# A change to a kernel

A Trainium2 kernel in raw Bass. Each change is traced through the code before it is run; then its result is given, and at the end why.

## The inputs

From the reference program:

~~~python
D_MODEL = 1024
BATCH = 1
SEQ = 256
DEPTH = 1
N_HEADS_ATTN = 8
HEAD_DIM = 64
ATTN_WIDTH = N_HEADS_ATTN * HEAD_DIM
IDX_HEADS = 8
IDX_DIM = 32
TOPK_MAX = 256
Q_BLOCK = 128
CONV_WIDTH = D_MODEL - ATTN_WIDTH
CONV_GROUPS = 8
CONV_K = 3
MIX_WIDTH = ATTN_WIDTH + CONV_WIDTH
ROPE_THETA = 500000.0
ROPE_DIM = HEAD_DIM // 4
D_FF = ((-(-8 * D_MODEL // 3)) + 255) // 256 * 256
DEEPNORM_ALPHA = (2.0 * DEPTH) ** 0.25
DEEPNORM_BETA = (8.0 * DEPTH) ** -0.25
EPS = 1e-5
NEG_INF = -1e30
IN_SPLITS = (ATTN_WIDTH, HEAD_DIM, HEAD_DIM, IDX_HEADS * IDX_DIM, IDX_DIM, IDX_HEADS,
             CONV_WIDTH, CONV_WIDTH, CONV_WIDTH)
IN_COLS = sum(IN_SPLITS)
DEPTH_2 = 2
N_MIXERS = 4
N_PER_MIXER = tuple((DEPTH_2 - m + N_MIXERS - 1) // N_MIXERS for m in range(N_MIXERS))
PLE_DIM = 256
ROPE_THETA_2 = 10000.0
EPS_2 = 1e-6
D_FF_2 = (-((-8 * D_MODEL) // 3) + 255) // 256 * 256
GLA_HEADS = 4
GLA_DK = D_MODEL // 2
GLA_DV = D_MODEL
GLA_HK = GLA_DK // GLA_HEADS
def setup_inputs(seed=0):
    out = dict(first_inputs(seed))
    for name, value in second_inputs(seed + 1).items():
        if name != "x":
            out[name + "_2"] = value
    return out
def setup_inputs(seed=0):
    import zlib
    import numpy as np
    out = dict(_drawn_inputs(seed))
    spreads = {}
    factors = {'ple_norm_2': 5.684,
     'gla_b_gate_f_2': 8.0,
     'gla_b_gate_b_2': 8.0,
     'diff_g_q_2': 3.644,
     'diff_g_k_2': 3.703,
     'diff_lam_q1_2': 2.864,
     'diff_lam_k1_2': 5.567,
     'diff_lam_k2_2': 6.176,
     'diff_g_sub_2': 2.796}
    for name, (base, spread) in spreads.items():
        noise = np.random.default_rng([zlib.crc32(name.encode()), seed]).standard_normal(out[name].shape)
        drawn = base * np.exp(spread * noise) if base else spread * noise
        out[name] = jnp.asarray(drawn.astype(out[name].dtype))
    for name, factor in factors.items():
        out[name] = (out[name] * factor).astype(out[name].dtype)
    return out
~~~

## The kernel

This version passes the check below. Parts that the changes do not touch are left out, as marked.

~~~python
from contextlib import ExitStack
import numpy as np
import concourse.bass as bass
from concourse import mybir
F32 = mybir.dt.float32
F32R = mybir.dt.float32r
ALU = mybir.AluOpType
ACT = mybir.ActivationFunctionType
AX = mybir.AxisListType.X
P = 128
T = 256
D = 1024
KT = D // P
# ... lines 14 to 40 left out
    at, n = {}, 0
    for name, k in rows:
        at[name] = n
# ... lines 44 to 80 left out
class Phase:
    def __init__(self, name, n, cols, tiles, dmas, by="split", loop=False, ahead=True, ring=True,
                 slot=None):
        self.name, self.n, self.cols, self.tiles, self.dmas = name, n, cols, tiles, dmas
        self.by, self.split, self.loop, self.ahead, self.ring = by, by == "split", loop, ahead, ring
        self.slot = slot
def plan():
    ffn = lambda k: [Phase(f"gate_up{k}", FT // 2, SLAB, 4, 2, loop=True), Phase(f"down{k}", KT, F, 1, 2, loop=True)]
    ple = lambda k: [Phase(f"ple_proj{k}", 1, 2048, 8, 1), Phase(f"ple_gate{k}", 2, SLAB, 4, 1)]
    ada = lambda i: Phase(f"ada{i}", 1, SLAB, 0, 1, by="mod", ahead=False, ring=False, slot=i % 2)
    direct = lambda name, slot: Phase(name, 1, SLAB, 4, 1, by="direct", ahead=False, slot=slot)
    phases = [
        ada(0), ada(1), ada(2), ada(3),
        Phase("in_kv", 1, 8 * KV, 0, 1, by="kv", ahead=False, ring=False, slot=0),
        Phase("in_q", 1, SLAB, 4, 1, by="direct", ahead=False, ring=False, slot=1), direct("in_gc", 0), direct("in_hc", 1), direct("in_gb", 0),
        Phase("out0", 2, SLAB, 4, 1, ring=False, slot=1), *ffn(0),
        Phase("gla_q", 1, SLAB, 4, 1), Phase("gla_z", 1, 8 * 3 * RANK, 0, 2, by="pe"),
        Phase("gla_k", 1, SLAB, 4, 1), Phase("gla_v", 2, SLAB, 2, 1), Phase("gla_r", 2, SLAB, 4, 1),
        Phase("out1", 2, SLAB, 4, 1), *ffn(1), *ple(1),
        Phase("diff_q", 2, SLAB, 4, 1), Phase("diff_k", 2, SLAB, 4, 1), Phase("diff_v", 2, SLAB, 2, 1),
        Phase("out2", 2, SLAB, 4, 1), *ffn(2), *ple(2),
# ... lines 102 to 123 left out
    for n, ph in enumerate(phases):
        ph.next = next((q for q in phases[n + 1:] if q.split), None) if ph.ahead else None
    return phases
PHASES = plan()
PH = {ph.name: ph for ph in PHASES}
class At:
    def __init__(self, i, it=None, b=None):
        self.i, self.it, self.b = i, it, b
        self.parity = i % 2 if it is None else (1 + b) % 2
    def of(self, values):
        if self.it is None:
            return values[self.i]
        step = values[3 + self.b] - values[1 + self.b]
        return self.it * step + values[1 + self.b]
    def lin(self, base, per):
        return base + self.i * per if self.it is None else self.it * (2 * per) + (base + (1 + self.b) * per)
def rounds(eng, ph, body):
    pairs = (ph.n - 2) // 2 if ph.loop else 0
    if not pairs:
        for i in range(ph.n):
            body(At(i))
        return
    body(At(0))
    with eng.Fori(0, pairs) as it:
        for b in range(2):
            body(At(it * 2 + (1 + b), it, b))
    for i in range(1 + 2 * pairs, ph.n):
        body(At(i))
# ... lines 152 to 154 left out
class Steps:
    def __init__(self, eng, own):
        self.eng, self.own, self.n = eng, own, {}
    def seen(self, sem, k=1):
        self.n[sem.name] = self.n.get(sem.name, 0) + k
    def next(self, sem, k=1):
        self.seen(sem, k)
        self.eng.wait_ge(sem, self.n[sem.name])
    def again(self, sem=None, less=0):
        sem = sem or self.own
        wait(self.eng, sem, self.n.get(sem.name, 0) - less)
    def did(self, ins, sem=None):
        sem = sem or self.own
        self.seen(sem)
        ins.then_inc(sem, 1)
    def link(self, ins, sem=None):
        self.did(ins, sem)
        self.again(sem)
# ... lines 173 to 186 left out
def build(nc, a, out):
    ctx = ExitStack()
    with ctx:
# ... lines 190 to 225 left out
        sq_sum = sb("sq_sum", T)
# ... lines 227 to 229 left out
        U = place["acthi"]
# ... lines 231 to 239 left out
        sq, pp = sb("sq", 2048, at=U), sb("pp", 2048, at=U + 4096)
# ... lines 241 to 282 left out
        G = [ctx.enter_context(nc.psum_tensor(f"gemm{i}", [P, 512], F32)) for i in range(4)]
        X = [ctx.enter_context(nc.psum_tensor(f"aux{i}", [P, 512], F32)) for i in range(4)]
        def sem(name):
            return ctx.enter_context(nc.semaphore(name))
# ... lines 287 to 295 left out
        kv_in, q_in, late_const_in = [sem("kv_in0"), sem("kv_in1")], sem("q_in"), sem("late_const_in")
        out_in = [sem("out_in0"), sem("out_in1")]
        hi_ready, lo_ready = sem("hi_ready"), sem("lo_ready")
        dve_summed = sem("dve_summed")
        z_done = sem("z_done")
        tile_done = sem("tile_done")
        dve_read = sem("dve_read")
        act_step, dve_step, pool_step = sem("act_step"), sem("dve_step"), sem("pool_step")
        setup_t, c_ready_t, c_ready, p_in = sem("setup_t"), sem("c_ready_t"), sem("c_ready"), sem("p_in")
# ... lines 305 to 311 stand in the diff
        vt_done, spread, attn_ready, gated_ready = sem("vt_done"), sem("spread"), sem("attn_ready"), sem("gated_ready")
        inverted, norm_ready = sem("inverted"), sem("norm_ready")
        rope_src, rope_cos, rot_done, rot_read, roped = (
            sem("rope_src"), sem("rope_cos"), sem("rot_done"), sem("rot_read"), sem("roped"))
        v_src, gc_ready, idx_done, relu_done, idx_acc = (
            sem("v_src"), sem("gc_ready"), sem("idx_done"), sem("relu_done"), sem("idx_acc"))
        mixed_ready, mod_done, mod_read = sem("mixed_ready"), sem("mod_done"), sem("mod_read")
        score_done, score_read, max_ready, exp_done, prob_ready = (
            sem("score_done"), sem("score_read"), sem("max_ready"), sem("exp_done"), sem("prob_ready"))
# ... lines 321 to 345 left out
        def tl(buf, t, n=1, w=T):
            if isinstance(t, int):
                return buf[:, t * w:(t + n) * w]
            return buf[:, bass.ds(t * w, n * w)]
# ... lines 350 to 398 left out
        sources = {
            "in_gc": columns(w_in, C_GC), "in_hc": columns(w_in, C_HC), "in_gb": columns(w_in, C_GB),
            "gate_up0": gate_up(a["w_gate"][0], 0, a["w_up"][0], 0), "down0": down(a["w_down"][0]),
            "gla_z": z_slab,
            "gla_q": columns(gla_in, 0), "gla_k": columns(gla_in, 512), "gla_v": columns(gla_in, 1024),
            "gla_r": columns(gla_in, 2048), "out1": columns(a["gla_w_out_2"][0], 0),
            "diff_q": columns(diff_in, 0), "diff_k": columns(diff_in, 1024), "diff_v": columns(diff_in, 2048),
            "out2": columns(a["diff_w_out_2"][0], 0),
        }
        for k in (1, 2):
            f_in, w_p = a["ffn_w_in_2"][k - 1], a["ple_w_proj_2"][k - 1]
            sources[f"gate_up{k}"] = gate_up(f_in, 0, f_in, F)
            sources[f"down{k}"] = down(a["ffn_w_out_2"][k - 1])
            sources[f"ple_proj{k}"] = lambda i, slot, w_p=w_p: [(flat(slot, 2, D), kmaj(w_p, 0, D))]
            sources[f"ple_gate{k}"] = columns(a["ple_w_gate_2"][k - 1], 0)
        def bank_of(ph, at, t):
            if ph.tiles == 2:
                return G[2 * at.parity + t], 512
# ... lines 417 to 423 stand in the diff
            first = isinstance(at.i, int) and at.i == 0
            if first and ph.name in WIDE:
                each = (4, 0, 0, 0)
            elif first and ph.name in ("ple_gate1", "ple_gate2"):
                each = (1, 0, 0, 0) if act else (0, 0, 0, 0)
            elif ph.name in EVICT_FIRST:
                each = (2, 0, 0, 0) if act else (1, 0, 0, 0)
            else:
                each = {1: (4,), 2: (2, 2), 4: (2, 2, 0, 0), 8: (4,) + 7 * (0,)}[ph.tiles]
            done = DONE_BEFORE.get(ph.name, 0) if first else 0
            return range(max(done, sum(each[:t])), sum(each[:t + 1]))
        def quarter_between(ph, at, t, act=False):
            if ph.name not in EVICT_FIRST or (at.i == 0 and ph.name in WIDE):
# ... lines 437 to 440 left out
        def follow(ph, at):
            if at.it is not None:
                return ph, At(at.i + 1, at.it, at.b + 1)
            if at.i + 1 < ph.n:
                return ph, At(at.i + 1)
            return (ph.next, At(0)) if ph.next else None
        FIRST_RES = {"out0": 5, "down0": 5 + KT, "out1": 5 + 2 * KT + 8, "out2": 5 + 4 * KT + 8}
# ... lines 448 to 450 left out
        def _(sp):
# ... lines 452 to 477 left out
            behind = {("ada0", 0): [lambda: load_ada(0), lambda: load_ada(1), load_x, lambda: load_kv(0), lambda: load_ada(2), lambda: load_ada(3),
# ... lines 479 to 482 left out
                      ("gate_up0", 0): parts(24, 25),
                      **{("gate_up0", i): parts(23 + i) for i in range(3, 9)}, ("gla_z", 0): [load_gates]}
            for ph in PHASES:
# ... lines 486 to 502 left out
                if ph.name == "gate_up0":
                    for i in range(ph.n):
                        load(At(i))
# ... lines 506 to 516 left out
        def _(pool):
# ... lines 518 to 545 left out
                        pool.tensor_tensor(tl(prod, j), tl(sg, j), tl(ut, j), ALU.mult).then_inc(prod_done, 1)
                        if not (isinstance(t, int) and t == 0):
                            wait(pool, acthi_ready, n)
                            pool.tensor_tensor(tl(actlo, t - 1), tl(prod, 1 - j), tl(acthi, t - 1).bitcast(F32),
                                               ALU.subtract).then_inc(actlo_ready, 1)
                rounds(pool, ph, body)
                wait(pool, acthi_ready, n0 + FT)
                pool.tensor_tensor(tl(actlo, FT - 1), tl(prod, 1), tl(acthi, FT - 1).bitcast(F32),
                                   ALU.subtract).then_inc(actlo_ready, 1)
# ... lines 555 to 568 stand in the diff
                if isinstance(m, int) and m == 0:
                    pool.tensor_copy(sq_sum[:, :], src).then_inc(sq_added, 1)
                else:
                    last = isinstance(m, int) and m == KT - 1
                    pool.tensor_tensor(sq_sum[:, :], sq_sum[:, :], src, ALU.add).then_inc(
                        squares_summed if last else sq_added, 1)
            def sum_squares_early(name):
                n, a0, ph = me.n.get(sq_ready.name, 0), me.n.get(sq_added.name, 0), PH[name]
                def body(at):
                    for t in range(ph.tiles):
                        m = at.lin(t, ph.tiles)
                        pool.wait_ge(sq_ready, m + (n + 1))
                        add_square(m, a0, dsq, t % 2 if ph.tiles > 1 else at.parity)
                rounds(pool, ph, body)
                me.seen(sq_ready, KT)
                me.seen(sq_added, KT - 1)
                me.seen(squares_summed)
            def ple(k):
                a0 = me.n.get(sq_added.name, 0)
                def square(m):
                    me.next(sq_ready)
# ... lines 590 to 599 left out
                me.seen(ple_sig)
# ... lines 601 to 603 left out
                if k == 1:
                    me.seen(sq_added, KT - 1)
                    me.seen(squares_summed)
            def layer_sums(name):
                n = me.n.get(ln_sq_ready.name, 0)
                for t in range(1, KT - 1):
                    pool.wait_ge(dve_read, FIRST_RES[name] + t + 1)
                    me.again()
                    me.did(pool.tensor_tensor(mean[:, :], tl(res, 0) if t == 1 else mean[:, :], tl(res, t), ALU.add))
                    pool.wait_ge(ln_sq_ready, n + t + 1)
                    ins = pool.tensor_tensor(sq_sum[:, :], tl(ln_sq, 0) if t == 1 else sq_sum[:, :], tl(ln_sq, t), ALU.add)
                    me.did(ins, sums_ready if t == KT - 2 else None)
                me.seen(ln_sq_ready, KT)
            layer_sums("out0")
            ffn(0)
            pool.wait_ge(tile_done, PH["down0"].tile0)
# ... lines 620 to 627 stand in the diff
                edge = 0 if d == 0 else CH - 1
                me.did(pool.memset(v3(seg[d][:, :], 16)[:, :, edge:edge + 1], 0.0), seg_ready)
            for d in range(2):
                pool.wait_ge(grow_ready, 2 * d + 2)
                me.did(pool.tensor_tensor(g_ke[d][:, :], g_k[:, :], g_ke[d][:, :], ALU.mult), ke_ready)
            for h in range(GH):
                pool.wait_ge(go_read, h + 1)
                pool.wait_ge(r_act, 2)
                me.did(pool.tensor_tensor(tl(g_r, 2 * h, 2), tl(g_o, 2 * h, 2), tl(g_r, 2 * h, 2), ALU.mult), gated)
            skip_squares("gate_up1")
            sum_squares_early("out1")
# ... lines 639 to 648 left out
            skip_squares("gate_up2")
            sum_squares_early("out2")
# ... lines 651 to 654 left out
        def _(act):
# ... lines 656 to 667 left out
            me.seen(setup_t)
# ... lines 669 to 683 left out
            def ahead(ph, at, q):
                nxt = follow(ph, at)
                if nxt is None:
                    return
                if q == 0:
                    wait(act, tile_done, at.lin(ph.tile0, ph.tiles))
                split(*nxt, q)
            def high_and_square(m, o, a0, src, hi, slots, parity):
# ... lines 692 to 694 left out
                act.activation(tl(slots, parity), tl(res, m), ACT.Square).then_inc(sq_ready, 1)
            def scaled_high_and_square(m, gain, a0, hi, slots):
                act.activation(tl(hi, m), tl(res, m), ACT.Copy, scale=gain).then_inc(ohi_ready, 1)
                wait(act, sq_added, m + (a0 - 1))
                act.activation(tl(slots, m % 2), tl(res, m), ACT.Square).then_inc(sq_ready, 1)
            def next_seen(scaled=False):
                for sem_ in (ohi_ready, sq_ready) if scaled else (om_ready, ohi_ready, sq_ready):
                    me.seen(sem_, KT)
                me.seen(sq_added, KT - 1)
            def prep(order=range(KT), free=None, squares=False, then=None, hi=ohi):
                if free:
                    wait(act, tile_done, free)
                for t in order:
# ... lines 708 to 711 left out
                    if squares:
                        me.did(act.activation(tl(sq, t), tl(res, t), ACT.Square), sq_ready)
            def root(bank, n, scale, e, dst, done=stat_done, ready=sd_ready):
                me.next(done)
                me.link(act.activation(dst, bank[:, 0:n], ACT.Ln, bias=eps[:, e:e + 1], scale=scale))
                me.did(act.activation(dst, dst, ACT.Exp, scale=-0.5), ready)
            def roots(pairs, scale, e, done=stat_done, ready=sd_ready):
# ... lines 719 to 721 left out
                me.again()
                for bank, dst in pairs:
                    me.did(act.activation(dst, dst, ACT.Exp, scale=-0.5), ready)
            def squares(groups, src, buf):
                for g in groups:
                    me.next(mixed_ready, 2)
                    me.did(act.activation(tl(buf, 2 * g, 2), tl(src, 2 * g, 2), ACT.Square), sq_ready)
# ... lines 729 to 734 left out
            me.again(res_in)
# ... lines 736 to 740 left out
            def tile_square(freed):
                def after(at, t, tiles):
                    m = at.lin(t, tiles)
                    wait(act, dve_read, m + (freed + 1))
                    act.activation(tl(ln_sq, m), tl(res, m), ACT.Square, scale=D ** -0.5).then_inc(ln_sq_ready, 1)
                return after
# ... lines 747 to 753 left out
            def gemm(name, one=None, after=None):
                ph = PH[name]
                def body(at):
                    for t in range(ph.tiles):
                        for q in quarters(ph, at, t, act=True):
                            ahead(ph, at, q)
                        if one:
                            one(ph, at, t)
                        if after:
                            after(at, t)
                rounds(act, ph, body)
# ... lines 765 to 773 left out
            me.again(om_ready)
# ... lines 775 to 780 left out
            tok = v3(X[0][:, 0:144], 2)
            me.did(act.activation(v3(vtok[:, :], 2)[:, :, 0:HD], tok[:, :, 0:HD], ACT.Copy), v_src)
            me.did(act.activation(v3(vtok[:, :], 2)[:, :, HD:72], tok[:, :, HD:72], ACT.Copy,
# ... lines 784 to 794 left out
            for t in range(4):
                take("in_gc", t, tl(gc, t), gc_ready)
                for q in {0: (0, 1), 2: (2, 3)}.get(t, ()):
                    split(PH["out0"], At(0), q)
# ... lines 799 to 807 left out
            def group_squares(g, ready, n):
                act.wait_ge(ready, n)
                me.did(act.activation(tl(mix_sq, 2 * g, 2), tl(mixed, 2 * g, 2), ACT.Square), sq_ready)
# ... lines 811 to 824 left out
            def beside_head(i):
                if i == 5:
                    group_root(0, G[0])
                if i >= 4:
                    split(PH["out0"], At(1), i - 4)
# ... lines 830 to 859 left out
            gemm("out0", after=lambda at, t: square0(at, t, 4))
            def layer_norm(n, squares):
                if n == 0:
                    ahead(PH["gate_up0"], At(0), 0)
                me.next(mean_ready)
                me.did(act.activation(sq_sum[:, :], mean[:, :], ACT.Square), mean_squared)
                me.next(var_ready)
                me.link(act.activation(rstd[:, 0:T], rstd[:, 0:T], ACT.Ln))
# ... lines 868 to 877 left out
                if n == 0:
                    for q in range(1, 4):
                        ahead(PH["gate_up0"], At(0), q)
                    return
                scale_residual(1, squares)
            def scale_residual(n, squares):
                g, b = (fold[:, 16:24], fold[:, 24:32]) if n == 0 else (A("ln2_g", 0, 8), A("ln2_b", 0, 8))
                for t in range(KT + 1):
# ... lines 886 to 888 left out
                    if squares and t:
                        me.again(res_ready, less=int(t < KT))
                        me.did(act.activation(tl(sq, t - 1), tl(res, t - 1), ACT.Square), sq_ready)
            def ffn(k):
# ... lines 893 to 896 left out
                def after(at, t):
# ... lines 898 to 906 left out
                gemm(f"gate_up{k}", after=after)
# ... lines 908 to 916 left out
                gemm(f"down{k}", after=early if k else scaled_then_square)
# ... lines 918 to 922 left out
            def out_gemm(name, row):
                a0, ph = me.n.get(sq_added.name, 0), PH[name]
                def after(at, t):
                    m = 4 * at.i + t
                    act.wait_ge(dve_read, FIRST_RES[name] + m + 1)
                    scaled_high_and_square(m, B("norm_ffn_2", row + m), a0, ohi, dsq)
                    for q in quarter_between(ph, at, t, act=True):
                        ahead(ph, at, q)
                gemm(name, after=after)
                next_seen(scaled=True)
# ... lines 933 to 940 stand in the diff
                me.link(act.activation(g_b[d][:, :], g_la[d][:, :], ACT.Abs))
                me.link(act.activation(g_b[d][:, :], g_b[d][:, :], ACT.Exp, scale=-1.0))
                me.did(act.activation(g_b[d][:, :], g_b[d][:, :], ACT.Ln, bias=ones[:, 0:1]), lg_ready)
            def v_dst(buf):
                return lambda at, t: buf[:, t * D + at.i * 512:t * D + at.i * 512 + 512]
            v_scale = lambda t: rstd[:, T + t:T + t + 1]
            act.wait_ge(z_ready, 1)
            ph = PH["gla_v"]
# ... lines 949 to 959 left out
            gemm("gla_v", v_evac, gla_after)
            gemm("gla_r")
# ... lines 962 to 965 left out
            def gated_square(h):
                act.wait_ge(go_read, h + 1)
                me.did(act.activation(tl(g_sq, 2 * h, 2), tl(g_o, 2 * h, 2), ACT.Square), sq_ready)
# ... lines 969 to 989 left out
            out_gemm("out1", 0)
            def ple(k):
                gemm(f"ple_proj{k}", evac(lambda at, t: tl(pp, t), pp_ready))
# ... lines 993 to 997 left out
                def after(at, t):
# ... lines 999 to 1007 left out
                    for q in quarter_between(ph, at, t, act=True):
                        ahead(ph, at, q)
                a0, ph = me.n.get(sq_added.name, 0), PH[f"ple_gate{k}"]
                gemm(f"ple_gate{k}", after=after)
# ... lines 1012 to 1021 left out
            for base, name in ((0, "diff_q"), (4, "diff_k")):
                def after(at, t, base=base):
# ... lines 1024 to 1035 left out
                gemm(name, after=after)
            gemm("diff_v", evac(v_dst(d_v), v_ready, v_scale))
# ... lines 1038 to 1075 left out
            out_gemm("out2", KT)
# ... lines 1077 to 1086 left out
        def _(dve):
            me = Steps(dve, dve_step)
            def low(ph, at, q):
                slot, w = (ph.slot + at.parity) % 2, ph.cols // 4
                hslot = (ph.j0 + at.parity) % 2
                src = out_w[hslot] if ph.name == "out0" else raw[slot]
                dve.wait_ge(hi_ready, at.lin(4 * ph.j0 + q + 1, 4))
                dve.tensor_tensor(wlo[hslot][:, q * w:(q + 1) * w], src[:, q * w:(q + 1) * w],
                                  whi[hslot][:, q * w:(q + 1) * w].bitcast(F32), ALU.subtract).then_inc(lo_ready, 1)
            def gemm(name, one=None, after=None, unroll=False):
                ph = PH[name]
                def body(at):
                    for t in range(ph.tiles):
                        nxt = follow(ph, at)
                        if nxt is not None:
                            for q in quarters(ph, at, t):
                                low(*nxt, q)
                        if one:
                            wait(dve, tile_done, at.lin(ph.tile0 + t + 1, ph.tiles))
                            one(at, t, bank_of(ph, at, t)[0])
                        if after:
                            after(at, t)
                if unroll:
                    for i in range(ph.n):
                        body(At(i))
                else:
                    rounds(dve, ph, body)
            def low_between(ph, at, t):
                nxt = follow(ph, at)
                if nxt is not None:
                    for q in quarter_between(ph, at, t):
                        low(*nxt, q)
            def next_lows(name):
                for q in range(DONE_BEFORE[name]):
                    low(*follow(PH[name], At(0)), q)
# ... lines 1122 to 1125 left out
            def prep(make, order=range(KT), free=None, hi=ohi, lo=olo):
                if free:
                    wait(dve, tile_done, free)
                def rest(t):
                    me.next(ohi_ready)
                    me.did(low_part(t, tl(om, t), hi, lo), olo_ready)
# ... lines 1132 to 1138 left out
            def modulate(i):
# ... lines 1140 to 1142 left out
                for k in range(last + 1):
# ... lines 1144 to 1148 left out
                    else:
                        ins = dve.scalar_tensor_tensor(acc, w, c, acc, ALU.mult, ALU.add)
                    if k < last:
                        me.link(ins)
                me.did(ins, dve_summed)
            def modulate_part(n):
# ... lines 1155 to 1160 left out
                for j in range(2):
                    k = 2 * part_ + j
                    w, c = buf[:, 512 * j:512 * (j + 1)], c_act[:, k:k + 1]
                    if k == 0:
                        me.link(dve.tensor_scalar(acc, w, c, None, ALU.mult))
                    else:
                        me.link(dve.scalar_tensor_tensor(acc, w, c, acc, ALU.mult, ALU.add),
# ... lines 1168 to 1174 left out
            me.did(dve.tensor_copy(cols_a[:, :], G[0][:, 0:NA]), dve_read)
            def first_modulation(h):
                dve.wait_ge(mod_done, 2 * h + 2)
                me.again(dve_read)
                mine = lambda ap: v3(ap, 2)[:, :, 4 * h:4 * h + 4]
                me.link(dve.tensor_tensor(mine(mod[:, 0:16]), mine(X[3][:, 0:16]), mine(A("b_ada", 0, 16)), ALU.add), mod_read)
                scale = mod[:, 8 + 4 * h:12 + 4 * h]
                me.did(dve.tensor_scalar(scale, scale, 1.0, None, ALU.add), mod_set)
# ... lines 1183 to 1186 left out
            me.seen(om_ready, KT)
# ... lines 1188 to 1192 left out
            me.link(dve.tensor_tensor(lam4[:, :, 0, :], lam4[:, :, 0, :], lam4[:, :, 1, :], ALU.mult))
            me.did(dve.tensor_reduce(lam[:, 0:2], lam4[:, :, 0, :], AX, ALU.add), lam_sum)
            def rope_keys():
# ... lines 1196 to 1201 left out
                me.again(rot_read)
                for t, rows, _, _ in parts:
                    ins = dve.tensor_tensor(tl(rope_out, t)[rows, :], tl(rope_out, t)[rows, :], tl(mixed, t)[rows, :], ALU.add)
                me.did(ins, roped)
            def rope_queries(t, bank, sin):
# ... lines 1207 to 1209 left out
                me.again(rot_read)
                me.did(dve.tensor_tensor(tl(rope_out, t, 2), tl(rope_out, t, 2), tl(mixed, t, 2), ALU.add), roped)
# ... lines 1212 to 1214 left out
            def add_heads(heads):
                for h in heads:
                    me.next(relu_done)
                    for tt, c0, n in BLOCKS:
                        w = vtok[:, 72 * tt + 64 + h:72 * tt + 65 + h]
                        r = relu[:, 384 * (h % 2) + c0:384 * (h % 2) + c0 + n]
                        if h:
                            me.again(idx_acc, less=1)
                            me.did(dve.scalar_tensor_tensor(score[:, c0:c0 + n], r, w, score[:, c0:c0 + n],
                                                            ALU.mult, ALU.add), idx_acc)
# ... lines 1225 to 1233 left out
            def short_conv(t):
# ... lines 1235 to 1238 left out
                me.link(dve.tensor_tensor(u[:, 2:T + 2], bank[:, 0:T], tl(gc, t), ALU.mult), dve_read)
                me.link(dve.tensor_scalar(tl(conv, t), u[:, 0:T], A("conv_w", t), None, ALU.mult))
                for j in (1, 2):
                    me.link(dve.scalar_tensor_tensor(tl(conv, t), u[:, j:j + T], A("conv_w", 4 * j + t), tl(conv, t),
                                                     ALU.mult, ALU.add))
            me.again(idx_acc)
            dve.wait_ge(late_const_in, 16)
            me.link(dve.tensor_tensor(kept[:, :], score[:, :], C("causal", 384), ALU.add))
            for _ in range(TOPK // 8):
                for tt, c0, n in BLOCKS:
                    me.did(dve.max(top8[:, 8 * tt:8 * tt + 8], kept[:, c0:c0 + n]))
                for tt, c0, n in BLOCKS:
                    me.again(less=1)
                    me.did(dve.match_replace(kept[:, c0:c0 + n], top8[:, 8 * tt:8 * tt + 8], kept[:, c0:c0 + n],
                                             TAKEN))
                me.again()
            me.link(dve.tensor_scalar(allow[:, :], kept[:, :], TAKEN / 1e3, NEG, ALU.is_gt, ALU.mult))
            me.did(dve.tensor_tensor(allow[:, :], allow[:, :], C("causal", 384), ALU.add))
# ... lines 1257 to 1274 left out
            def mix_low(*tiles):
                for t in tiles:
                    me.next(ohi_ready)
                    me.did(low_part(t, tl(mixed, t), ohi, olo), olo_ready)
            def masked_maxima(i):
# ... lines 1280 to 1283 left out
                me.link(dve.scalar_tensor_tensor(lg, X[0][:, 0:384], HD ** -0.5, allow[:, :],
                                                 ALU.mult, ALU.add), score_read)
# ... lines 1286 to 1294 left out
            me.again()
            for q in range(4):
                low(PH["out0"], At(0), q)
            modulate_part(10)
            masked_maxima(0)
            for i in range(NH):
# ... lines 1301 to 1309 left out
                else:
                    gated_conv(i - 4)
                    low(PH["out0"], At(1), i - 4)
# ... lines 1313 to 1321 left out
            me.link(dve.tensor_tensor(mod[:, 16:24], X[3][:, 16:24], A("b_ada", 16, 8), ALU.add), mod_read)
            me.next(lam_exp)
            me.link(dve.tensor_tensor(lam[:, 4:5], lam[:, 3:4], lam[:, 2:3], ALU.subtract))
            me.link(dve.tensor_scalar(lam[:, 4:5], lam[:, 4:5], -LAMBDA_INIT, None, ALU.add))
            me.did(dve.tensor_scalar(lam[:, 5:6], B("diff_g_sub_2"), 1.0 - LAMBDA_INIT, None, ALU.mult))
            dve.wait_ge(res_scaled, 1)
            me.seen(pv_done, NH)
            def residual(tiles, gate=None, scaled=0):
                def one(at, t, bank):
# ... lines 1331 to 1333 left out
                    if gate is None:
                        ins = dve.tensor_tensor(tl(res, m), bank[:, 0:T], tl(res, m), ALU.add)
                    else:
                        g = mod[:, gate + m:gate + m + 1] if isinstance(m, int) else mod[:, bass.ds(m + gate, 1)]
                        ins = dve.scalar_tensor_tensor(tl(res, m), bank[:, 0:T], g, tl(res, m), ALU.mult, ALU.add)
                    ins.then_inc(dve_read, 1)
                return one
            def add_to_residual(name, gate=None, after=None, scaled=0):
                gemm(name, residual(PH[name].tiles, gate, scaled), after)
                me.seen(dve_read, PH[name].tiles * PH[name].n)
            def second_fold():
                dve.wait_ge(mod_done, 10)
                me.link(dve.tensor_tensor(mod[:, 24:40], X[3][:, 24:40], A("b_ada", 24, 16), ALU.add), mod_read)
                me.link(dve.tensor_scalar(mod[:, 32:40], mod[:, 32:40], 1.0, None, ALU.add))
                me.did(dve.tensor_tensor(fold[:, 0:8], A("ln1_g", 0, 8), mod[:, 32:40], ALU.mult))
                me.link(dve.tensor_tensor(fold[:, 8:16], A("ln1_b", 0, 8), mod[:, 32:40], ALU.mult))
                me.did(dve.tensor_tensor(fold[:, 8:16], fold[:, 8:16], mod[:, 24:32], ALU.add))
# ... lines 1351 to 1353 left out
                me.link(dve.tensor_tensor(fold[:, 40:48], A("ln2_b", 0, 8), B("norm_mix_2", 0, 8), ALU.mult))
# ... lines 1355 to 1358 left out
            def layer_norm(n):
                me.again(dve_read)
                me.next(mean_done)
                me.link(dve.tensor_scalar(mean[:, :], X[0][:, 0:T], 1.0 / D, None, ALU.mult), mean_ready)
# ... lines 1363 to 1368 left out
                def rest(t):
                    me.next(om_ready)
                    me.next(ohi_ready)
                    me.did(low_part(t, tl(om, t), ohi, olo), olo_ready)
                me.next(mean_done)
                me.next(mean_squared)
                me.link(dve.tensor_tensor(rstd[:, 0:T], X[1][:, 0:T], sq_sum[:, :], ALU.subtract))
                me.link(dve.tensor_scalar(rstd[:, 0:T], rstd[:, 0:T], 0.0, EPS1, ALU.max, ALU.add), var_ready)
# ... lines 1377 to 1379 left out
                me.again(centered)
# ... lines 1381 to 1387 left out
                me.again(centered)
# ... lines 1389 to 1392 left out
                me.again(centered)
                scale(6, 2)
                rest(4)
                if n == 0:
                    low(PH["gate_up0"], At(1), 0)
                for t in range(5, KT):
                    rest(t)
                if n == 0:
                    for q in range(1, 4):
                        low(PH["gate_up0"], At(1), q)
            def root():
                me.next(sd_ready)
            def out_gemm(name, row):
                assert me.n[dve_read.name] == FIRST_RES[name]
                def rest(m):
                    me.next(ohi_ready)
                    me.did(scaled_low(m, B("norm_ffn_2", row + m), ohi, olo), olo_ready)
                def after(at, t):
# ... lines 1411 to 1414 left out
                add_to_residual(name, None, after)
                rest(KT - 1)
            def ffn(k):
# ... lines 1418 to 1431 left out
                gemm(f"gate_up{k}", one, None if k else part_beside, unroll=k == 0)
                if k == 0:
                    dve.wait_ge(mod_done, 12)
                    me.link(dve.tensor_tensor(mod[:, 40:48], X[3][:, 40:48], A("b_ada", 40, 8), ALU.add), mod_read)
                d, h = me.n.get(dve_read.name, 0), me.n.get(ohi_ready.name, 0)
                def early(at, t):
# ... lines 1438 to 1440 left out
                    dve.wait_ge(dve_read, at.lin(d + 1, 1))
                    dve.tensor_scalar(tl(om, m), tl(res, m), gain, None, ALU.mult).then_inc(om_ready, 1)
                    dve.wait_ge(ohi_ready, at.lin(h + 1, 1))
                    dve.tensor_tensor(tl(olo, m), tl(om, m), tl(ohi, m).bitcast(F32), ALU.subtract).then_inc(olo_ready, 1)
                def inputs(at, t):
                    if at.it is not None or at.i:
                        return
                    for layer in range(2):
                        me.next(p_trans)
                        me.link(dve.tensor_copy(tl(p_hi, layer, w=512), X[2 + layer][:, :]))
# ... lines 1451 to 1453 left out
                if k:
                    for sem_ in (om_ready, ohi_ready, olo_ready):
                        me.seen(sem_, KT)
            def ple(k):
                gemm(f"ple_proj{k}")
                root()
                ph = PH[f"ple_gate{k}"]
                def rest(t):
                    me.next(ohi_ready)
                    me.did(scaled_low(t, B("norm_mix_2", KT + t), dhi, xlo), olo_ready)
                def add(t):
                    if t == KT - 1:
                        dve.wait_ge(ple_sig, k * KT)
                        me.link(dve.tensor_tensor(tl(prod, t % 2), tl(sg, t % 2), tl(pp, t), ALU.mult))
                    else:
                        me.next(ple_prod)
                    me.did(dve.tensor_tensor(tl(res, t), tl(res, t), tl(prod, t % 2), ALU.add), ple_added)
                def one(at, t, bank):
                    m = 4 * at.i + t
                    wait(dve, ple_sig, KT * (k - 1) + m - 1)
                    me.did(dve.tensor_tensor(tl(gt, t % 2), bank[:, 0:T], rstd[:, 0:T], ALU.mult), ple_in)
                    low_between(ph, at, t)
                    add(m)
                    if k == 1 and m:
                        rest(m - 1)
                gemm(f"ple_gate{k}", one)
                if k == 1:
                    rest(KT - 1)
# ... lines 1482 to 1489 stand in the diff
                ins = dve.tensor_tensor(g_z[o:o + RANK, :], X[1][o:o + RANK, 0:T], rstd[o:o + RANK, 0:T], ALU.mult)
            me.did(ins, z_ready)
            def scaled(buf, ready, k=None):
                def one(at, t, bank):
                    m = 4 * at.i + t
                    if k is None:
                        ins = dve.tensor_tensor(tl(buf, m), bank[:, 0:T], rstd[:, 0:T], ALU.mult)
                    else:
# ... lines 1498 to 1508 stand in the diff
                    t = 2 * (b % 2) + half
                    ins = dve.tensor_scalar(tl(g_la[b // 2], t), X[b][:, half * T:(half + 1) * T],
                                            B("gla_b_gate_f_2" if b < 2 else "gla_b_gate_b_2", t), None, ALU.add)
                me.did(ins, la_read)
            gemm("gla_k", scaled(g_k, dve_read))
            ends = lambda buf, d: v3(buf[:, :], 16)[:, :, CH - 1:CH] if d == 0 else v3(buf[:, :], 16)[:, :, 0:1]
            for d in range(2):
                me.next(lg_ready)
                me.link(dve.scalar_tensor_tensor(g_la[d][:, :], g_la[d][:, :], 0.0, g_b[d][:, :], ALU.min,
# ... lines 1518 to 1520 left out
                me.link(dve.tensor_tensor_scan(way(g_b[d]), way(seg[d]), way(g_la[d]), 0.0, ALU.mult, ALU.add),
                        b_ready)
                me.did(dve.tensor_copy(v3(total[:, 16 * d:16 * d + 16], 16), ends(g_b[d], d)))
            def gla_after(at, t):
                if at.i == 1 and t == 1:
                    for d in range(2):
                        me.next(grow_ready, 2)
                        me.again()
# ... lines 1529 to 1531 left out
            gemm("gla_v", None, gla_after)
            def key_decays(at, t):
                if at.i or t != 1:
                    return
                me.again(dve_read)
                for d in range(2):
                    me.link(dve.tensor_copy(v3(decay[:, 16 * d:16 * d + 16], 16), ends(g_la[d], d)))
# ... lines 1539 to 1541 left out
            gemm("gla_r", scaled(g_r, r_ready), key_decays)
# ... lines 1543 to 1547 left out
            for h in range(GH):
                me.next(gs_done)
                me.link(dve.tensor_tensor(v3(g_m[:, :], 2), v3(G[0][:, :], 2), bc(C("gla_mask", 2 * P), 2),
# ... lines 1551 to 1554 left out
                me.did(dve.tensor_tensor(v3(tl(g_st, h % 2), 2), m4[:, :, 0, :], m4[:, :, 1, :], ALU.add), st_ready)
# ... lines 1556 to 1560 left out
                step = lambda n, m, k, u: dve.scalar_tensor_tensor(S(n), S(m), k, u, ALU.mult, ALU.add)
                me.link(dve.tensor_copy(S(3), X[1][:, 0:T]), u_read)
                me.did(step(4, 3, dec(1, 2), X[0][:, 0:T]), u_read)
                me.link(dve.tensor_copy(S(0), G[2][:, 0:T]))
                me.link(step(1, 0, dec(0, 1), G[3][:, 0:T]))
# ... lines 1566 to 1575 left out
            def gated_low(*tiles):
                for t in tiles:
                    me.next(ohi_ready)
                    me.did(dve.tensor_tensor(gated_lo(t), gated_om(t), gated_hi(t).bitcast(F32), ALU.subtract), olo_ready)
# ... lines 1580 to 1588 left out
            out_gemm("out1", 0)
# ... lines 1590 to 1602 left out
            def turn(r):
                me.next(qk_rot)
                me.again(qk_ready)
# ... lines 1606 to 1608 left out
                me.again(qk_rot_read)
                me.did(dve.tensor_tensor(pair(r), d_t1[:, :], d_t2[:, :], ALU.add), qk_ready)
            for base, name in ((0, "diff_q"), (4, "diff_k")):
                def after(at, t, base=base):
# ... lines 1613 to 1620 left out
                gemm(name, scaled(d_q if base == 0 else d_k, qk_src), after)
            gemm("diff_v", None, lambda at, t: turn(6 + t) if at.i == 0 else None)
# ... lines 1623 to 1626 left out
            def low_pair(g):
                for t in (2 * g, 2 * g + 1):
                    me.next(ohi_ready)
                    me.did(low_part(t, tl(om, t), xhi, xlo), olo_ready)
            for i in range(NH + 3):
                if i < NH:
# ... lines 1633 to 1637 left out
                    me.again()
                    me.did(dve.tensor_scalar(neg_max[:, s:s + 4], neg_max[:, s:s + 4], HD ** -0.5, None, ALU.mult),
                           max_ready)
                if 1 <= i <= NH:
                    me.next(exp_done, 2)
                    s = 4 * ((i - 1) % 2)
                    me.link(dve.reciprocal(rsum[:, s:s + 4], sums[:, s:s + 4]))
# ... lines 1645 to 1648 left out
                    me.again()
                    for qt in range(2):
                        ins = dve.scalar_tensor_tensor(tl(d_p, s + qt), tl(d_p, s + 2 + qt),
                                                       rsum[:, s + 2 + qt:s + 3 + qt], tl(d_p, s + qt),
                                                       ALU.mult, ALU.add)
# ... lines 1654 to 1665 left out
            out_gemm("out2", KT)
# ... lines 1667 to 1673 left out
        def _(pe):
# ... lines 1675 to 1685 left out
            def gemm(name, freed, shape="plain", olo_from=None, order=range(KT), after=None, before=None,
# ... lines 1687 to 1689 left out
                def body(at):
# ... lines 1691 to 1700 left out
                    if first and ph.name in WIDE:
                        for n_, k in enumerate(order):
                            for t in range(ph.tiles) if n_ < wide else (0,):
                                if t == 0:
                                    pe.wait_ge(olo_ready, olo_from + n_ + 1)
# ... lines 1706 to 1711 left out
                        for t in range(ph.tiles):
# ... lines 1713 to 1716 left out
                            if after:
                                after(at, t)
                        return
                    for t in range(ph.tiles):
# ... lines 1721 to 1739 left out
                        for n_, k in enumerate(ks):
                            if first and t == 0 and olo_from is not None:
                                pe.wait_ge(olo_ready, olo_from + n_ + 1)
# ... lines 1743 to 1752 left out
                        if after:
                            after(at, t)
                    if first and shape == "down":
                        banks.settle(G[1])
                rounds(pe, ph, body)
                if shape == "gate_up":
                    end = FT * (int(name[-1]) + 1)
                    for t in range(4):
                        banks.skip(G[t], gate_in if t % 2 == 0 else up_in, end)
# ... lines 1762 to 1770 stand in the diff
                    ins = pe.matmul(X[0][:, T + tt:T + tt + 1], sq_sum[:, tt * P:(tt + 1) * P], ones[:, 0:1],
                                    start=True, stop=True, skip_group_check=True)
                ins.then_inc(stat_done, 1)
            def group_stats(groups, mat, buf, ready_banks):
                for n, g in enumerate(groups):
                    bank = ready_banks[n % len(ready_banks)]
                    banks.claim(bank, sd_ready)
                    me.next(sq_ready)
# ... lines 1779 to 1811 left out
            banks.claim(G[0], dve_read)
# ... lines 1813 to 1931 left out
            for i in range(NH):
                if i + 1 < NH:
                    scores(i + 1)
                if i < 4:
                    projection("in_hc", i, dve_read)
# ... lines 1937 to 1950 left out
            def first_sums():
# ... lines 1952 to 1955 left out
                pe.matmul(X[1][:, 0:T], ones[:, :], sq_sum[:, :], start=True, stop=False)
            def layer_norm():
                pe.wait_ge(dve_read, STREAM[0] + KT)
# ... lines 1959 to 1962 left out
            STREAM = [banks.n[dve_read.name]]
            def out_columns(i, ts, ks, first, last):
                ph = PH["out0"]
                hi, lo = (slab_view(ph, b[(ph.j0 + i) % 2], "plain") for b in (whi, wlo))
                for t in ts:
                    if first:
                        banks.claim(G[t], dve_read)
                    for n, k in enumerate(ks):
                        if t == 0 and i == 0:
                            pe.wait_ge(olo_ready, OUT_ORDER.index(k) + 1)
# ... lines 1973 to 1989 left out
            def ffn(k, stat):
                def after(at, t):
                    if stat and t == 0 and at.it is None and at.i == 0:
                        stats()
                if k == 0:
                    banks.claim(X[3], mod_read)
                gemm(f"gate_up{k}", gate_in, shape="gate_up", olo_from=next_operand(), after=after)
# ... lines 1997 to 1999 left out
                STREAM[0] = banks.n[dve_read.name]
# ... lines 2001 to 2016 left out
                gemm(f"down{k}", dve_read, shape="down", after=between)
            def ple(k):
                start = next_operand()
                gemm(f"ple_proj{k}", pp_ready, shape="ple")
                stats()
                gemm(f"ple_gate{k}", ple_in, olo_from=start)
            layer_norm()
            keep_warm(X[2], 4)
            ffn(0, False)
# ... lines 2026 to 2041 stand in the diff
                banks.claim(X[b], la_read)
                for half in range(2):
                    t = 2 * (b % 2) + half
                    ins = pe.matmul(X[b][:, half * T:(half + 1) * T],
                                    wgate[32 * (b // 2):32 * (b // 2) + RANK, P * t:P * (t + 1)],
                                    g_z[32 * (b // 2):32 * (b // 2) + RANK, :], start=True, stop=True)
                ins.then_inc(la_done, 1)
            gemm("gla_k", dve_read)
            gemm("gla_v", v_ready, shape="token")
            gemm("gla_r", r_ready)
# ... lines 2052 to 2054 left out
            def head_squares(h, bank, c0, last):
                if c0 == 0:
                    banks.claim(bank, sd_ready)
                me.next(sq_ready)
# ... lines 2059 to 2118 left out
            gemm("out1", dve_read, olo_from=start, operand=(gated_hi, gated_lo),
# ... lines 2120 to 2132 left out
            for base, name in ((0, "diff_q"), (4, "diff_k")):
                def after(at, t, base=base):
                    r = base + 2 * at.i
                    if r == 0 and t == 1:
                        stats(tok=True)
# ... lines 2138 to 2144 left out
                gemm(name, qk_src, olo_from=start if base == 0 else None, after=after, operand=(dhi, xlo))
            gemm("diff_v", v_ready, shape="token", operand=(dhi, xlo), after=lambda at, t: partners(6 + t) if at.i == 0 else None)
# ... lines 2147 to 2184 left out
            gemm("out2", dve_read, olo_from=start, operand=(xhi, xlo),
# ... lines 2186 to 2212 left out
~~~

## The check

Each version is built for the chip and then run in the instruction-level simulator with its race detector on. The run must end, and the outputs must be finite and agree with the reference within bounds. A version can fail by a data race, a semaphore race, a deadlock, NaN or inf, wrong values, a read of memory that it has not written, or a refusal by the build. The simulator fills memory that was never written with NaN and refuses most reads of bytes that still belong to an earlier tile. The race detector takes semaphore waits and drains, with what follows from them, as order. Queue order serves between TensorE's matmuls and transposes, except in the row-tile case below; on another engine it does not order a compute instruction's write after an earlier compute instruction's read, whatever the distance. It also counts as data races, when nothing orders them, two engines on one PSUM bank and 32-partition quadrant, reads included; two matmuls from different row tiles of one tiling mode into one bank and quadrant; and two Pool instructions in which different Q7 cores both read or both write the same 16 partitions, the cores being counted from each operand's start partition. A wait on an engine's compute instruction covers its earlier compute instructions. Most reads of SBUF or PSUM bytes last written under another tensor's name are refused, padding included.

## Change 1, to the kernel above

~~~diff
--- before.py
+++ after.py
@@ -305,7 +305,7 @@
         lam_sum, lam_exp = sem("lam_sum"), sem("lam_exp")
         om_ready, ohi_ready, olo_ready = sem("om_ready"), sem("ohi_ready"), sem("olo_ready")
         sq_ready, stat_done, sd_ready = sem("sq_ready"), sem("stat_done"), sem("sd_ready")
-        squares_summed = sem("squares_summed")
+        squares_summed, gla_summed = sem("squares_summed"), sem("gla_summed")
         mean_done, mean_ready, mean_squared, centered, normed, res_ready = (
             sem("mean_done"), sem("mean_ready"), sem("mean_squared"), sem("centered"), sem("normed"), sem("res_ready"))
         ln_sq_ready, var_ready = sem("ln_sq_ready"), sem("var_ready")
@@ -417,7 +417,7 @@
             if ph.tiles == 8:
                 return (G + X[1:])[t % 7], T
             return G[at.parity if ph.tiles == 1 else t], T
-        WIDE = ("gate_up0", "out1", "out2")
+        WIDE = ("gate_up0", "gla_q", "out1", "out2")
         EVICT_FIRST = ("out1", "out2", "ple_gate1", "ple_gate2")
         DONE_BEFORE = {"out0": 4, "gate_up0": 4, "gate_up1": 2, "gate_up2": 2, "diff_q": 2}
         def quarters(ph, at, t, act=False):
@@ -555,14 +555,6 @@
             SQ_BEFORE = {"gla_z": 4, "gate_up1": GH, "gate_up2": 4}
             def skip_squares(name):
                 me.seen(sq_ready, SQ_BEFORE[name])
-            def sum_squares():
-                me.next(sq_ready, 2)
-                me.did(pool.tensor_tensor(sq_sum[:, :], tl(sq, 0), tl(sq, 1), ALU.add))
-                for t in range(2, KT):
-                    me.next(sq_ready)
-                    me.again()
-                    ins = pool.tensor_tensor(sq_sum[:, :], sq_sum[:, :], tl(sq, t), ALU.add)
-                    me.did(ins) if t < KT - 1 else me.did(ins, squares_summed)
             def add_square(m, a0, slots, parity, n=None):
                 wait(pool, sq_added, m + a0)
                 src = tl(slots, parity)
@@ -620,8 +612,7 @@
             pool.dma_start(pin[:, :].rearrange("p (l t n) -> p l t n", l=2, t=2),
                            a["p_2"].rearrange("l b (t p) n -> p l (b t) n", p=P)).then_inc(p_in, 16)
             layer_sums("down0")
-            skip_squares("gla_z")
-            sum_squares()
+            me.seen(sq_ready, KT)
             pool.wait_ge(z_ready, 1)
             for d in range(2):
                 me.link(pool.memset(seg[d][:, :], 1.0))
@@ -933,8 +924,10 @@
             def next_quarters(name):
                 for q in range(DONE_BEFORE[name]):
                     ahead(PH[name], At(0), q)
-            gemm("gla_q")
+            ahead(PH["gla_q"], At(0), 0)
             root(X[0], T + 2, 1.0 / D, 1, rstd[:, :])
+            for q in range(1, 4):
+                ahead(PH["gla_q"], At(0), q)
             gemm("gla_k")
             for d in range(2):
                 act.wait_ge(la_read, 2 * d + 2)
@@ -1482,8 +1475,12 @@
             layer_norm(0)
             ffn(0)
             layer_norm(1)
-            for q in range(3):
-                low(PH["gla_k"], At(0), q)
+            SQUARED = 4
+            for t in range(1, KT):
+                dve.wait_ge(sq_ready, SQUARED + t + 1)
+                me.link(dve.tensor_tensor(sq_sum[:, :], tl(sq, 0) if t == 1 else sq_sum[:, :], tl(sq, t), ALU.add),
+                        gla_summed if t == KT - 1 else None)
+            low(PH["gla_k"], At(0), 0)
             root()
             me.next(z_done)
             for o in (0, 32):
@@ -1498,11 +1495,12 @@
                         ins = dve.scalar_tensor_tensor(tl(buf, m), bank[:, 0:T], k, rstd[:, 0:T], ALU.mult, ALU.mult)
                     me.did(ins, ready)
                 return one
-            low(PH["gla_k"], At(0), 3)
             take_q = scaled(g_q, dve_read, GDK ** -0.5)
             for t in range(4):
                 wait(dve, tile_done, PH["gla_q"].tile0 + t + 1)
                 take_q(At(0), t, bank_of(PH["gla_q"], At(0), t)[0])
+            for q in range(1, 4):
+                low(PH["gla_k"], At(0), q)
             for b in range(4):
                 me.next(la_done)
                 for half in range(2):
@@ -1762,9 +1760,9 @@
                 if shape == "down":
                     banks.skip(G[0], freed, base + ph.n)
                     banks.skip(G[1], freed, base + ph.n)
-            def stats(tok=False):
+            def stats(tok=False, summed=squares_summed):
                 banks.claim(X[0], sd_ready)
-                me.next(squares_summed)
+                me.next(summed)
                 me.seen(sq_ready, KT)
                 ins = pe.matmul(X[0][:, 0:T], ones[:, :], sq_sum[:, :], start=True, stop=True)
                 for tt in range(TT if tok else 0):
@@ -2026,16 +2024,16 @@
             layer_norm()
             keep_warm(X[2], 4)
             start = next_operand()
+            gemm("gla_q", dve_read, olo_from=start)
             ph = PH["gla_z"]
             slot = ph.slot
             pe.wait_ge(landed[slot], ph.landed[0])
             banks.claim(X[1], z_ready)
             for k in range(KT):
-                pe.wait_ge(olo_ready, start + k + 1)
                 ins = pe.matmul(X[1][0:48, 0:T], raw[slot][:, 48 * k:48 * (k + 1)], tl(om, k),
                                 start=(k == 0), stop=(k == KT - 1))
             ins.then_inc(z_done, 1)
-            gemm("gla_q", dve_read, after=lambda at, t: stats(tok=True) if t == 2 else None)
+            stats(tok=True, summed=gla_summed)
             pe.wait_ge(z_ready, 1)
             pe.wait_ge(gates_in, 32)
             for b in range(4):
~~~

### Trace

1. The hunks in order.
- Semaphores: `gla_summed` is added.
- `WIDE` gains `"gla_q"`. This touches `quarters` and the PE loop over banks G[0..3].
- Pool: `sum_squares` is deleted, which touches `sq`, `sq_sum`, `sq_ready` and `squares_summed`.
- Pool main line: `skip_squares("gla_z")` and `sum_squares()` become `me.seen(sq_ready, KT)`.
- ACT: `gemm("gla_q")` becomes `ahead` quarter 0, the root, then quarters 1 to 3.
- DVE: seven additions into `sq_sum` follow `layer_norm(1)`, then `low` of gla_k quarter 0. The other three quarters come after `take_q`.
- PE: `stats` takes the semaphore it waits on.
- PE: gla_q runs before gla_z and waits on `olo_ready`; gla_z drops its own waits; `stats` comes after gla_z and waits on `gla_summed`.

2. `gla_summed`. DVE increments it only at t = 7, through `me.link(ins, gla_summed)`. `did` counts 1 and `again` waits for it. For t = 1 to 6 the semaphore is None, so the own step is incremented and waited on. PE does `me.next(gla_summed)`, value 1, once. One producer and one increment meet this wait. It closes.

3. DVE sums. `SQUARED = 4`, so the waits on `sq_ready` are 6 at t=1, 7 at t=2 and 12 at t=7. ACT increments are 4 mixed groups, then 8 for `sq`. At t=1 both sq 0 and sq 1 are written (6 = 4+2). At t=7 all eight are (12). The inputs are SBUF tensors, legal for VectorE. Each dependent add is separated by a semaphore wait; the Trainium skill on VectorE says that the automatic DRAIN after each op does not make a same-engine read-after-write safe.

4. Does another engine still use `sq_sum` when DVE writes it? Pool's `layer_sums("down0")` wrote it for the layer norm, and ACT then wrote mean squared into it. DVE itself read that in `me.link(dve.tensor_tensor(rstd[:, 0:T], X[1][:, 0:T], sq_sum[:, :], ...))` after `me.next(mean_squared)`. ACT's write follows the mean sums through `mean_ready`. PE reads `sq_sum` for this layer norm in its matmul into X[1], and DVE waits on the second `mean_done` before that subtraction. It closes on the printed lines.

5. Could the new order deadlock? PE gla_q needs `olo_ready` from DVE's `layer_norm(1)`, which precedes the sums. Its banks G[0] and G[1] wait for down0's `dve_read`, G[2] and G[3] for gate_up0's `gate_in` and `up_in`. ACT's `ahead(PH["gla_q"], At(0), 0)` waits for `tile_done` at gla_q's tile0, which is down0's end, and splits gla_k quarter 0. DVE's `low` of that quarter waits for that `hi_ready`. DVE `root()` waits for ACT's root, that for PE `stats`, and that for `gla_summed`, already issued. PE reaches `stats` after four gla_q tiles in four separate banks, none needing a release by `take_q`. Lows 1 to 3 wait for ACT's quarters 1 to 3, issued after the root. No cycle shows. The SP waits for raw slots are in left-out lines.

6. gla_z without its waits: `om` is read after gla_q, and gla_q waited `olo_ready` to start+8. Each `olo_ready` follows DVE's `om`/`ohi` waits in `rest`, so `om` is complete. X[1] is claimed as before. `stats` writes X[0] and ACT reads it after `stat_done`. The new order closes.

7. `squares_summed`. Pool no longer increments it for GLA and PE no longer takes it there. The first later use is out1: Pool raises it to 1 and PE's next wait is 1. The two sides move together.

8. Pool's count of `sq_ready`. Before: `skip_squares("gla_z")` added `SQ_BEFORE["gla_z"]` = 4; `me.next(sq_ready, 2)` added 2; six further `next` calls added 6. That gives 12. Then `skip_squares("gate_up1")` added GH = 4, giving 16. After: `me.seen(sq_ready, KT)` adds 8 only, and `skip_squares("gate_up1")` gives 12. Does something else make up the 4? ACT's increments are unchanged: 4 mixed groups, 8 of `sq`, and 4 from `gated_square(h)`, 16 before out1. DVE's own constant `SQUARED = 4` confirms that four precede the eight. Nothing in the hunk replaces the skipped 4.

9. What the low count does. `sum_squares_early("out1")` takes n = 12 and waits `pool.wait_ge(sq_ready, m + (n + 1))`.
- m=0: wait 13, met by the first gated square (h=0). The wait needed is 17.
- m=3: wait 16, met by the last gated square.
- m=4: wait 17, met by out1's square 0.
- m=7: wait 20, met by square 3.
So at m=0 Pool runs `pool.tensor_copy(sq_sum[:, :], src)` with src = `dsq` slot 0, while ACT's write of that slot, `act.activation(tl(slots, m % 2), tl(res, m), ACT.Square).then_inc(sq_ready, 1)`, has not happened.

10. Does another wait hold Pool back? `wait(pool, sq_added, m + a0)` at m=0 asks for 0 here, since a0 is still 0 at out1, so it does not hold Pool back. The earlier waits, `go_read` up to 4 and `r_act` 2, belong to the gating multiply and precede out1. ACT's write waits for `dve_read` at FIRST_RES["out1"]+1, a residual add that Pool does not wait on. In the other direction, ACT's `wait(act, sq_added, m + (a0 - 1))` at m=0 asks for a0-1, already reached before Pool's copy. So Pool's read of slot 0 and ACT's write of slot 0 have no order either way. At m=1 the same holds with slot 1: Pool waits 14 and ACT waits only for a0.

11. Consequences further on: Pool reaches `squares_summed` without the last four squares, so the norm of out1 would also be wrong. Pool may also find in `dsq` bytes that were never written or that belong to another tensor; the placement of `dsq` is left out, so that cannot be settled. The later `skip_squares("gate_up2")` carries the same deficit into out2.

12. Weighing. The GLA reordering itself closes. The lost 4 in Pool's `sq_ready` count leaves ACT's writes and Pool's reads of `dsq` unordered on every schedule. An early read of unwritten or foreign bytes comes second, since it depends on time and placement. Wrong sums rank third. The forecast is a data race on `dsq` at out1.

Verdict before the run: it fails with a data race (chance of passing: 4 in 100).

### Result

The version read memory that it had not written, or went out of bounds.

~~~text
RuntimeError: Attempt to read data for sbuf tensor dsq_129 (id: 87) accessed memory that's potentially conflicting with
  - g_ke0_151 (line 201, 
~~~

## Trying a fix

Step 8 finds the lost 4, and step 9 the early read of `dsq` at out1, which the message calls `dsq_129` (id 87). Step 11 allows for foreign bytes: here those of `g_ke0_151`, to which line 201 belongs. The message is cut there.

~~~diff
--- before.py
+++ after.py
@@ -613,4 +613,5 @@
                            a["p_2"].rearrange("l b (t p) n -> p l (b t) n", p=P)).then_inc(p_in, 16)
             layer_sums("down0")
+            skip_squares("gla_z")
             me.seen(sq_ready, KT)
             pool.wait_ge(z_ready, 1)
~~~

Pool again counts 4 + 8 + 4 = 16 squares before `sum_squares_early("out1")`, so its first wait is 17 and each `dsq` slot is read after ACT's square. The later `skip_squares("gate_up2")` starts from the right total too. The line only moves a count and adds no wait or space. What remains is a second fault behind the first, such as a raw-slot release in left-out SP lines or reuse of `sq`; that is the smaller risk. Chance of passing: 83 in 100.

The patched version passed the check.

The run confirms the restored 4. It cures the fault: each later wait on `sq_ready` again stands for a completed square, and the waits for out2 are put right with it. Nothing is given up, since Pool skips these increments in its count and does not wait there. The pass covers the whole reordering, but no hunk was tested alone, and the patched version was not run on a chip.

## Why change 1 failed

The rule that decides is the check's own: most reads of SBUF or PSUM bytes last written under another tensor's name are refused, and Pool's `tensor_copy` from `dsq` is one of them. Before the change, `skip_squares("gla_z")` kept Pool's program-side count in step with ACT's increments, so the wait at m=0 stood for out1's first square. A chip would be harmed too (not run): the code leaves the read without a wait on its producer, so stale bytes could be summed as squares.

The trace in hindsight. The cause was reached in steps 8 to 10; the kind of failure was not. Step 11 said of `dsq` that its bytes may belong to another tensor, and step 12 ranked that second, "since it depends on time and placement". What was assumed is that the race report would come first. Step 9's own numbers spoke against it: the wait of 13 is met by the first of four gated squares, so Pool is held only by its own gating multiplies before it, while ACT's square at m=0 needs `dve_read` from out1's first tile. Pool's read thus very likely comes well before ACT's write, and at that moment the slot holds whatever was there last. No printed line writes `dsq` before out1, though left-out lines could. Without such a write the check fails the version for the read, whether the bytes are unwritten or another tensor's, and only the name of the neighbour needs the placement.

The missing order that steps 9 and 10 found is real, though no run reported it as a race. In the patched version the wait of 17 supplies it.

To carry over. When a change deletes a consumer of a semaphore counted in the program, recount every later absolute wait on it, including the skipped increments that belonged to the deleted block. If a wait comes out too low on a buffer whose slot has not yet been written, ask what the bytes hold at that moment before forecasting a race.
